# A change to a kernel

A Trainium2 kernel in raw Bass. Each change is traced through the code before it is run; then its result is given, and at the end why.

## The inputs

From the reference program:

~~~python
D_MODEL = 1024
BATCH = 1
SEQ = 1024
DEPTH = 2
CHUNK = 64
D_MIX = D_MODEL
M_HEADS = 4
M_HEAD_DIM = 128
M_WIDTH = M_HEADS * M_HEAD_DIM
CONV_K = 4
A_HEADS = 8
A_KV_HEADS = 2
A_HEAD_DIM = 64
A_WIDTH = A_HEADS * A_HEAD_DIM
A_KV_WIDTH = A_KV_HEADS * A_HEAD_DIM
WINDOW = 128
WIN_CHUNKS = WINDOW // CHUNK
ROPE_THETA = 10000.0
D_FF = 4 * D_MODEL
EPS = 1e-6
SPLIT_SIZES = (M_WIDTH, M_WIDTH, M_WIDTH, M_HEADS, M_HEADS, M_WIDTH, A_WIDTH, A_KV_WIDTH, A_KV_WIDTH)
P_IN = sum(SPLIT_SIZES)
kernel_name = 'hymba_mlstm_swa_block'
_drawn_inputs = setup_inputs
def setup_inputs(seed: int = 0) -> dict:
    key = jax.random.key(seed)
    ks = jax.random.split(key, 16)
    f32 = jnp.float32
    x = jax.random.normal(ks[0], (BATCH, SEQ, D_MODEL), f32)
    norm1_g = 1.0 + 0.02 * jax.random.normal(ks[1], (DEPTH, D_MODEL), f32)
    w_in = jax.random.normal(ks[2], (DEPTH, D_MODEL, P_IN), f32) * D_MODEL ** -0.5
    conv_w = jax.random.normal(ks[3], (DEPTH, CONV_K, 2 * M_WIDTH), f32) * CONV_K ** -0.5
    conv_b = 0.02 * jax.random.normal(ks[4], (DEPTH, 2 * M_WIDTH), f32)
    i_bias = 0.1 * jax.random.normal(ks[5], (DEPTH, M_HEADS), f32)
    f_bias = jnp.broadcast_to(jnp.linspace(3.0, 6.0, M_HEADS, dtype=f32), (DEPTH, M_HEADS)) + 0.1 * jax.random.normal(ks[6], (DEPTH, M_HEADS), f32)
    gate_b = jnp.concatenate([i_bias, f_bias], axis=-1)
    mlstm_norm_g = 1.0 + 0.02 * jax.random.normal(ks[7], (DEPTH, M_WIDTH), f32)
    q_norm_g = 1.0 + 0.02 * jax.random.normal(ks[8], (DEPTH, A_HEAD_DIM), f32)
    k_norm_g = 1.0 + 0.02 * jax.random.normal(ks[9], (DEPTH, A_HEAD_DIM), f32)
    sinks = 0.5 * jax.random.normal(ks[10], (DEPTH, A_HEADS), f32)
    w_out = jax.random.normal(ks[11], (DEPTH, D_MIX, D_MODEL), f32) * D_MIX ** -0.5
    norm2_g = 1.0 + 0.02 * jax.random.normal(ks[12], (DEPTH, D_MODEL), f32)
    w_ff1 = jax.random.normal(ks[13], (DEPTH, D_MODEL, D_FF), f32) * D_MODEL ** -0.5
    w_ff2 = jax.random.normal(ks[14], (DEPTH, D_FF, D_MODEL), f32) * D_FF ** -0.5
    return {'x': x, 'norm1_g': norm1_g, 'w_in': w_in, 'conv_w': conv_w, 'conv_b': conv_b,
            'gate_b': gate_b, 'mlstm_norm_g': mlstm_norm_g, 'q_norm_g': q_norm_g, 'k_norm_g': k_norm_g,
            'sinks': sinks, 'w_out': w_out, 'norm2_g': norm2_g, 'w_ff1': w_ff1, 'w_ff2': w_ff2}
def setup_inputs(seed=0):
    import zlib
    import numpy as np
    out = dict(_drawn_inputs(seed))
    spreads = {}
    factors = {'norm1_g': 3.334,
     'conv_b': 6.906,
     'mlstm_norm_g': 5.852,
     'q_norm_g': 8.0,
     'k_norm_g': 8.0,
     'sinks': 8.0}
    for name, (base, spread) in spreads.items():
        noise = np.random.default_rng([zlib.crc32(name.encode()), seed]).standard_normal(out[name].shape)
        drawn = base * np.exp(spread * noise) if base else spread * noise
        out[name] = __import__('jax').numpy.asarray(drawn.astype(out[name].dtype))
    for name, factor in factors.items():
        out[name] = (out[name] * factor).astype(out[name].dtype)
    return out
~~~

## The kernel

This version passes the check below. Parts that the changes do not touch are left out, as marked.

~~~python
import math
from contextlib import ExitStack
import concourse.bass as bass
from concourse import mybir
F32 = mybir.dt.float32
F32R = mybir.dt.float32r
BF16 = mybir.dt.bfloat16
ALU = mybir.AluOpType
ACT = mybir.ActivationFunctionType
AX = mybir.AxisListType
P = 128
D = 1024
S = 1024
DEPTH = 2
NT = S // P
KT = D // P
MH = 4
AH, KVH, DH = 8, 2, 64
TAPS = 4
FF = 4 * D
CH = FF // 256
EPS = 1e-6
UA, UB, UC, UF = 10, 12, 8, 4 * CH
U = UA + UB + UC + UF
GW = 258
# ... lines 26 to 29 left out
RING = 4
def trunk_kernel(nc, x, wtoken, wstream, rows, norm_g, cols, rope, consts, selector, out):
    LN_KAPPA = math.log(4.0 * math.sqrt(P))
    es = ExitStack()
    with es:
        def sem(name):
            return es.enter_context(nc.semaphore(name))
# ... lines 37 to 51 left out
        woh = wide_w("woh", [P, KT, D], F32R)
        wol = wide_w("wol", [P, KT, D], F32R)
        xs = Region(wide.at)("xs", [P, NT, D], F32)
        qk_r = Region(wide.at)
        qkT = qk_r("qkT", [P, NT, 2 * MH, P], F32)
        ring_r = Region(qk_r.at)
        raw = [ring_r(f"raw{s}", [P, 4 * GW], F32) for s in range(RING)]
# ... lines 59 to 65 left out
        ident = keep("ident", [P, P], F32)
# ... lines 67 to 119 left out
        gst = [tc(f"gst{b}", [P, MH, P], F32) for b in range(2)]
# ... lines 121 to 139 left out
        kTs = tr_("kTs", [P, MH, P], F32)
        kwn = tr_("kwn", [P, MH, P], F32)
        hn = tr_("hn", [P, MH, P], F32)
        mixf = tr_("mixf", [P, MH, P], F32)
# ... lines 144 to 152 left out
        ybuf = [tn(f"y{b}", [P, D], F32) for b in range(2)]
        junk = tn("junk", [P, D], F32)
        assert tn.at <= nc.sbuf_usable_end
        ps = es.enter_context(nc.psum_tensor("ps", [P, 8, 512], F32))
        G, SB, TB, OB = 0, 2, 4, 6
        zD = nc.dram_tensor("zD", [NT, P, ZW], F32, kind="Internal").ap()
        xD = nc.dram_tensor("xD", [NT, P, D], F32, kind="Internal").ap()
# ... lines 160 to 163 left out
        s_pass = sem("s_pass")
        s_x0 = [sem(f"s_x0{t}") for t in range(NT)]
        s_const = sem("s_const")
        s_par = sem("s_par")
        s_gain = sem("s_gain")
        s_raw = [sem(f"s_raw{s}") for s in range(RING)]
        w_hi, w_lo = sem("w_hi"), sem("w_lo")
        p_pe, p_act, p_dve, p_pool, p_sp = [sem(f"p_{n}") for n in ("pe", "act", "dve", "pool", "sp")]
        s_castb, s_half, s_mult = sem("s_castb"), sem("s_half"), sem("s_mult")
        n_ss, n_v, n_rs, n_y, n_tr, n_hi, n_lo = [sem(f"n_{n}") for n in ("ss", "v", "rs", "y", "tr", "hi", "lo")]
        s_spill = sem("s_spill")
        a_gN, a_abs, a_exp, a_ln, a_logf = [sem(f"a_{n}") for n in ("gN", "abs", "exp", "ln", "logf")]
        a_b, a_bN, a_aN, a_row, a_rz, a_del, a_scan = [sem(f"a_{n}") for n in ("b", "bN", "aN", "row", "rz", "del", "scan")]
        a_min, a_eM, a_eR, a_neg, a_mn, a_em, a_emN = [sem(f"a_{n}") for n in ("min", "eM", "eR", "neg", "mn", "em", "emN")]
        a_done, a_ev = sem("a_done"), sem("a_ev")
        a_out = [sem(f"a_out{b}") for b in range(4)]
        b_zq = [sem(f"b_zq{b}") for b in range(2)]
        b_gt = sem("b_gt")
        b_sq, b_ss, b_v10, b_rs, b_rc, b_rsn, b_add, b_rq = [sem(f"b_{n}") for n in ("sq", "ss", "v10", "rs", "rc", "rsn", "add", "rq")]
        b_v = [sem(f"b_v{b}") for b in range(2)]
        b_one = sem("b_one")
        b_qkt, b_qS, b_k, b_kp, b_sc, b_mx, b_nm, b_sk = [sem(f"b_{n}") for n in ("qkt", "qS", "k", "kp", "sc", "mx", "nm", "sk")]
        b_p, b_es, b_pt, b_pa, b_pd, b_pv, b_den, b_rd, b_ctx, b_ct, b_at = [
            sem(f"b_{n}") for n in ("p", "es", "pt", "pa", "pd", "pv", "den", "rd", "ctx", "ct", "at")]
        b_ao = [sem(f"b_ao{b}") for b in range(2)]
        b_go = [sem(f"b_go{b}") for b in range(2)]
# ... lines 190 to 196 stand in the diff
        c_ht, c_mix, c_mh, c_ml, c_op, c_x, c_ah, c_al = [sem(f"c_{n}") for n in ("ht", "mix", "mh", "ml", "op", "x", "ah", "al")]
        f_u, f_rel, f_uh, f_ub, f_ul, f_y, f_acc = [sem(f"f_{n}") for n in ("u", "rel", "uh", "ub", "ul", "y", "acc")]
        s_out = sem("s_out")
        PHASES = 4
        def alone(eng):
            eng.sem_inc(s_pass, 1)
# ... lines 203 to 210 left out
        def _(sp):
            def unit_a(l, n, slot):
                sp.wait_ge(w_lo, l * U + max(n + 1, RING))
                sp.dma_start(raw[slot][:], wtoken[l, n]).then_inc(s_raw[slot], 16)
            def unit(l, n, slot):
                sp.wait_ge(w_lo, l * U + (n + 1))
                sp.dma_start(raw[slot][:, 0:D], wstream[l, n - UA]).then_inc(s_raw[slot], 16)
            with sp.Fori(0, DEPTH) as l:
# ... lines 219 to 227 left out
                with sp.Fori(0, NT) as t:
                    sp.dma_start(xD[t], xs[:, t, :]).then_inc(s_spill, 16)
                for n in range(RING, UA):
# ... lines 231 to 237 left out
                for p in range(3):
                    unit(l, UA + p, (2 + p) % RING)
                sp.wait_ge(s_spill, (l + 1) * (16 * NT))
                barrier(sp, p_sp, (p_pe, p_act, p_dve, p_pool), l * PHASES + 1)
                def load_v(i, a, first):
                    sp.dma_start(v1[a][:, :, 0:DH], zD[i, :, ZA + 640:ZV].rearrange("p (g d) -> p g d", d=DH)).then_inc(b_v[a], 16)
                    sp.dma_start(v0[a][0:64, :, 0:DH], zD[i, 0:64, ZA + 640:ZV].rearrange("p (g d) -> p g d", d=DH)).then_inc(b_v[a], 16)
                    if not first:
                        sp.dma_start(v0[a][64:128, :, 0:DH], zD[i - 1, 64:128, ZA + 640:ZV].rearrange("p (g d) -> p g d", d=DH)
                                     ).then_inc(b_v[a], 16)
                def load_b(j, last):
                    if not last:
# ... lines 250 to 256 left out
                        for k in range(3):
                            s = (2 + k) % RING
                            sp.wait_ge(w_lo, l * U + (j * 3 + k) + (UA + RING + 1))
                            sp.dma_start(raw[s][:, 0:D], wstream[l, j * 3 + (k + 3)]).then_inc(s_raw[s], 16)
                        for a in range(2):
# ... lines 262 to 267 stand in the diff
                        sp.dma_start(gD[j, :, x * 512:(x + 1) * 512], acc[x][:]).then_inc(b_go[x], 16)
                load_v(0, 0, True)
                load_v(1, 1, False)
# ... lines 271 to 278 stand in the diff
                def load_c(j, first):
                    for p in range(2):
                        i = j * 2 + p
                        if not first:
                            sp.wait_ge(c_kv, l * NT + (i - 1))
                            sp.wait_ge(c_mix, l * NT + (i - 1))
# ... lines 285 to 289 left out
                                     ).then_inc(c_in[p], 16)
                        sp.dma_start(gst[p][:], gD[:, :, bass.ds(i * P, P)].rearrange("h p t -> p h t")
                                     ).then_inc(c_in[p], 16)
                        sp.dma_start(att[p][:], aD[i].rearrange("p (h d) -> p h d", h=MH)).then_inc(c_in[p], 16)
                        sp.dma_start(xt[p][:], xD[i]).then_inc(c_in[p], 16)
                load_c(0, True)
                for k in range(RING, UC):
                    unit(l, UA + UB + k, (1 + k) % RING)
                with sp.Fori(1, NT // 2) as j:
                    load_c(j, False)
                sp.dma_start(gB[:], norm_g[l, 1].partition_broadcast(P)).then_inc(s_gain, 16)
                for k in range(RING):
                    unit(l, UA + UB + UC + k, (1 + k) % RING)
                barrier(sp, p_sp, (p_pe, p_act, p_dve, p_pool), l * PHASES + 3)
                with sp.Fori(1, CH) as c:
                    for k in range(RING):
                        sp.wait_ge(w_lo, l * U + (c * RING + k) + (UA + UB + UC + 1))
                        sp.dma_start(raw[(1 + k) % RING][:, 0:D], wstream[l, (c * RING + k) + (UB + UC)]
                                     ).then_inc(s_raw[(1 + k) % RING], 16)
                barrier(sp, p_sp, (p_pe, p_act, p_dve, p_pool), l * PHASES + 4)
# ... lines 310 to 314 left out
        slotC = [UC // RING] * RING
        slotF = [CH] * RING
        per_layer = [slotA[s] + slotB[s] + slotC[s] + slotF[s] for s in range(RING)]
        def landed(eng, l, slot, before, use):
            eng.wait_ge(s_raw[slot], (l * (16 * per_layer[slot]) + use * 16) + 16 * (before + 1))
        @block.scalar
        def _(act):
            def split_a(l, slot, before, use):
                landed(act, l, slot, before, use)
                nc.scalar.copy(whi[slot][:], raw[slot][:]).then_inc(w_hi, 1)
            def split_hi(l, slot, before, use, dst):
                landed(act, l, slot, before, use)
                nc.scalar.copy(dst, raw[slot][:, 0:D]).then_inc(w_hi, 1)
# ... lines 328 to 331 left out
            def norm_hi(nb, t):
                act.wait_ge(n_tr, nb * NT + (t + 1 + 2))
                bank = (TB, OB)[t % 2]
# ... lines 335 to 337 left out
            act.dma_start(ident[:], consts[0]).then_inc(s_const, 16)
# ... lines 339 to 344 left out
            nc.scalar.copy(identb[:], ident[:]).then_inc(s_castb, 1)
            nc.scalar.copy(maskb[:], zst[0][:, 0:P]).then_inc(s_castb, 1)
            with act.Fori(0, DEPTH) as l:
# ... lines 348 to 404 left out
                def step_b(j, last):
# ... lines 406 to 408 left out
                    def copy_q(a):
                        act.wait_ge(b_qkt, T[a] + 1)
                        act.wait_ge(b_sc, T[a] + 1)
                        nc.scalar.copy(qS[:], ps[:, TB, :]).then_inc(b_qS, 1)
# ... lines 413 to 434 left out
                    def copy_pT(a):
                        act.wait_ge(b_pt, T[a] + 2)
                        act.wait_ge(b_pv, T[a] + 1)
                        nc.scalar.copy(pT[:, 0:4, :].rearrange("p h k -> p (h k)"), ps[:, TB, :]).then_inc(b_pa, 1)
                    def store_ctx(a):
                        act.wait_ge(b_ct, T[a] + 1)
                        act.wait_ge(b_ao[1 - a], (l * 4 + j) * 16 + 16 * a + 1)
                        nc.scalar.copy(atb[:], ps[:, TB, :]).then_inc(b_at, 1)
                        act.wait_ge(b_at, T[a] + 2)
                        act.dma_start(aD[j * 2 + a], atb[:]).then_inc(b_ao[a], 16)
                    def split(k, jj):
                        s = (2 + k) % RING
                        act.wait_ge(b_g, l * 24 + jj * 6 + (2 * k + 2 - 6))
                        split_hi(l, s, slotA[s], jj, whi[s][:, 0:D])
# ... lines 449 to 453 left out
                    if not last:
                        split(0, j + 1)
                    copy_pT(1); ev_conv(2)
                    if not last:
# ... lines 458 to 460 left out
                    if not last:
# ... lines 462 to 466 left out
                step_b(0, False)
                with act.Fori(1, MH - 1) as j:
                    step_b(j, False)
                step_b(MH - 1, True)
# ... lines 471 to 480 stand in the diff
                    for h in range(MH):
                        e = nc.scalar.activation(pc[:, h, :], ps[:, SB, h * P:(h + 1) * P], ACT.Exp,
                                                 bias=aN[:, bass.ds(i * MH + h, 1)])
                    e.then_inc(c_p, 1)
# ... lines 485 to 500 stand in the diff
                    s = (1 + k) % RING
                    split_hi(l, s, slotA[s] + slotB[s] + slotC[s], 0, whi[s][:, 0:D])
                square(nb, 0); square(nb, 1)
                first_unit(0)
# ... lines 505 to 520 left out
                def split_f(c, k):
# ... lines 522 to 526 left out
                    split_hi(l, s, slotA[s] + slotB[s] + slotC[s], c, whi[s][:, 0:D])
                relu(0, 0); relu(0, 1)
                relu(0, 2); relu(0, 3)
                with act.Fori(1, CH) as c:
# ... lines 531 to 537 left out
        def _(pool):
            pool.sem_inc(w_lo, RING)
            nc.gpsimd.memset(half[:], -0.5).then_inc(s_half, 1)
            pool.wait_ge(s_half, 1)
            def lo(l, n, slot, hi_ap, lo_ap):
                pool.wait_ge(w_hi, l * U + n + 1)
                nc.gpsimd.tensor_tensor(lo_ap, raw[slot][:, 0:D], hi_ap.bitcast(F32), ALU.subtract).then_inc(w_lo, 1)
            def scale(nb, t):
                pool.wait_ge(n_ss, nb * NT + (t + 2))
                alone(pool)
                nc.gpsimd.tensor_scalar(ssA[:, t:t + 1], ssA[:, t:t + 1], 1.0 / D, EPS, ALU.mult, ALU.add).then_inc(n_v, 1)
# ... lines 549 to 562 left out
            with pool.Fori(0, DEPTH) as l:
                def tables(a, T, n):
                    pool.wait_ge(b_zq[a], n * 32 + 32)
                    pool.wait_ge(b_rc, T + 1)
                    for m in range(2):
                        g = rowp[:, m * DH:(m + 1) * DH].rearrange("p (a d) -> p a d", a=2)
                        cosb = ropeT[a][:, 0:32].unsqueeze(1).to_broadcast([P, 2, 32])
                        nc.gpsimd.tensor_tensor(gcs[a][:, m, 0, :].rearrange("p (a d) -> p a d", a=2), g, cosb, ALU.mult)
                        nc.gpsimd.tensor_tensor(gcs[a][:, m, 1, 0:32], rowp[:, m * DH + 32:m * DH + 64], ropeT[a][:, 64:96], ALU.mult)
                        e = nc.gpsimd.tensor_tensor(gcs[a][:, m, 1, 32:64], rowp[:, m * DH:m * DH + 32], ropeT[a][:, 32:64], ALU.mult)
                    e.then_inc(b_gt, 1)
                def swapped(a, T):
                    pool.wait_ge(b_gt, T + 1)
                    pool.wait_ge(b_add, T + 1)
                    for m, c0, nh in ((0, 0, AH), (1, 512, KVH)):
                        z3 = zq[a][:, c0:c0 + nh * DH].rearrange("p (h d) -> p h d", d=DH)
                        o3 = rsn[:, c0:c0 + nh * DH].rearrange("p (h d) -> p h d", d=DH)
                        for d0, d1 in ((0, 32), (32, 0)):
                            e = nc.gpsimd.tensor_tensor(
                                o3[:, :, d0:d0 + 32], z3[:, :, d1:d1 + 32],
                                gcs[a][:, m, 1, d0:d0 + 32].unsqueeze(1).to_broadcast([P, nh, 32]), ALU.mult)
                    e.then_inc(b_rsn, 1)
                def roots(a, T):
                    pool.wait_ge(b_ss, T + 1)
                    alone(pool)
                    nc.gpsimd.tensor_scalar(ssb[a][:], ssb[a][:], 1.0 / DH, EPS, ALU.mult, ALU.add).then_inc(b_v10, 1)
                    pool.wait_ge(b_v10, T + 1)
                    nc.gpsimd.tensor_tensor(rsb[a][:], ssb[a][:], half[:, 0:1].to_broadcast([P, 10]), ALU.pow).then_inc(b_rs, 1)
                def unit_a(n):
                    pool.wait_ge(w_hi, l * U + (n + 1))
                    nc.gpsimd.tensor_tensor(wlo[n % RING][:], raw[n % RING][:], whi[n % RING][:].bitcast(F32), ALU.subtract).then_inc(w_lo, 1)
                scales_and_units(l * 2, unit_a)
                for n in range(RING, UA):
# ... lines 596 to 600 left out
                lo(l, UA, 2, whi[2][:, 0:D], wlo[2][:, 0:D])
                lo(l, UA + 1, 3, whi[3][:, 0:D], wlo[3][:, 0:D])
                swapped(1, l * NT + 1)
                lo(l, UA + 2, 0, whi[0][:, 0:D], wlo[0][:, 0:D])
                barrier(pool, p_pool, (p_pe, p_sp, p_dve, p_act), l * PHASES + 1)
                def step_b(j, last):
                    if not (isinstance(j, int) and j == 0):
                        lo(l, j * 3 + (UA + 2), 0, whi[0][:, 0:D], wlo[0][:, 0:D])
                    if not last:
                        T, n = l * NT + (j * 2 + 2), l * 4 + j + 1
                        tables(0, T, n); tables(1, T + 1, n)
                        lo(l, j * 3 + (UA + 3), 2, whi[2][:, 0:D], wlo[2][:, 0:D])
                        swapped(0, T)
                        roots(0, T); roots(1, T + 1)
                        lo(l, j * 3 + (UA + 4), 3, whi[3][:, 0:D], wlo[3][:, 0:D])
                        swapped(1, T + 1)
                step_b(0, False)
                with pool.Fori(1, MH - 1) as j:
# ... lines 619 to 638 stand in the diff
                with pool.Fori(1, CH) as c:
                    for k in range(RING):
                        s = (1 + k) % RING
                        lo(l, c * 4 + (FB + k), s, whi[s][:, 0:D], wlo[s][:, 0:D])
                barrier(pool, p_pool, (p_pe, p_sp, p_dve, p_act), l * PHASES + 4)
        @block.tensor
        def _(pe):
            pe.sem_inc(n_tr, 2)
            for s_ in (b_sc, b_pt, b_pv):
                pe.sem_inc(s_, 1)
            pe.sem_inc(c_op, 2)
            def norm_t(nb, t):
                bank = (TB, OB)[t % 2]
                pe.wait_ge(n_y, nb * NT + (t + 1))
                pe.wait_ge(n_lo, nb * NT + (t + 1))
                for k in range(KT):
                    mm = pe.transpose(ps[:, bank + k // 4, (k % 4) * P:(k % 4) * P + P], ybuf[t % 2][:, k * P:(k + 1) * P], ident[:])
                mm.then_inc(n_tr, 1)
            def three(out_ap, pairs):
                n = 3 * len(pairs)
                c = 0
                for lh, ll, rh, rl in pairs:
                    for a, b in ((lh, rh), (lh, rl), (ll, rh)):
                        mm = pe.matmul(out_ap, a, b, start=(c == 0), stop=(c == n - 1))
                        c += 1
                return mm
            pe.wait_ge(s_const, 64)
            with pe.Fori(0, DEPTH) as l:
# ... lines 667 to 674 left out
                def group(g, s0):
                    pe.wait_ge(w_lo, l * U + g * 2 + (2 + RING))
# ... lines 677 to 680 left out
                pe.wait_ge(w_lo, l * U + (2 + RING))
# ... lines 682 to 689 left out
                def rows_t():
                    pe.wait_ge(a_aN, l + 1)
                    pe.wait_ge(n_lo, l * (2 * NT) + (NT + 2))
                    for t in range(NT):
                        pe.matmul(ps[0:MH, SB + t // 4, (t % 4) * P:(t % 4) * P + P], bN[:, t * MH:(t + 1) * MH], ident[:], start=True, stop=True)
                        mm = pe.matmul(ps[0:MH, TB + t // 4, (t % 4) * P:(t % 4) * P + P], aN[:, t * MH:(t + 1) * MH], ident[:], start=True, stop=True)
                    mm.then_inc(a_row, 1)
                def rows_m():
                    pe.wait_ge(a_neg, l + 1)
                    for t in range(NT):
                        mm = pe.matmul(ps[:, OB + 1, 64 + t * MH:64 + (t + 1) * MH], Mneg[:, t * P:(t + 1) * P], ident[0:MH, 0:MH], start=True, stop=True)
                    mm.then_inc(a_mn, 1)
# ... lines 702 to 709 left out
                def step_b(j):
                    T = [l * NT + j * 2, l * NT + (j * 2 + 1)]
                    H = l * 24 + j * 6
                    def big(x):
                        k3 = x // 2
                        s = (2 + k3) % RING
                        if x % 2 == 0:
                            pe.wait_ge(w_lo, l * U + j * 3 + (UA + k3 + 1 + RING))
                        pe.wait_ge(b_ev, H + (x + 1))
                        c = (x % 2) * 512
                        mm = three(ps[:, G + x % 2, :],
# ... lines 721 to 723 left out
                    def qk_t(a):
# ... lines 725 to 732 left out
                        for m in range(5):
                            mm = pe.transpose(ps[:, TB + m // 4, (m % 4) * P:(m % 4) * P + P],
                                              rq[:, m].rearrange("p a d -> p (a d)"), ident[:])
                        mm.then_inc(b_qkt, 1)
                    def scores(a):
# ... lines 738 to 741 left out
                        for h in range(AH):
# ... lines 743 to 745 left out
                            mm = pe.matmul(ps[64:128, SB + h // 4, m * P:(m + 1) * P], qS[b0:b0 + DH, m * P + 64:(m + 1) * P],
                                           kown[a][b0:b0 + DH, :], start=True, stop=True)
                        mm.then_inc(b_sc, 1)
                    def p_t(a):
# ... lines 750 to 757 left out
                        for h in range(AH):
                            mm = pe.transpose(ps[:, TB + h // 4, (h % 4) * P:(h % 4) * P + P], pr[:, h, :], ident[:])
                        mm.then_inc(b_pt, 1)
                    def pv(a):
# ... lines 762 to 768 left out
                        for h in range(AH):
                            o = (h % 4) * (DH + 2)
                            pe.matmul(ps[0:64, OB + h // 4, o:o + DH + 1], pT[:, h, 0:64], v0[a][:, h // 4, :], start=True, stop=True)
                            mm = pe.matmul(ps[64:128, OB + h // 4, o:o + DH + 1], pT[:, h, 64:128], v1[a][:, h // 4, :], start=True, stop=True)
                        mm.then_inc(b_pv, 1)
                    def c_t(a):
# ... lines 775 to 777 left out
                        for m in range(4):
                            mm = pe.transpose(ps[:, TB, m * P:(m + 1) * P], ctxb[:, m * P:(m + 1) * P], ident[:])
                        mm.then_inc(b_ct, 1)
# ... lines 781 to 786 left out
                with pe.Fori(0, MH) as j:
                    step_b(j)
                barrier(pe, p_pe, (p_act, p_sp, p_dve, p_pool), l * PHASES + 2)
                def project(T, p, n):
# ... lines 791 to 795 left out
                    mm = three(ps[:, G + n, :], [(mxh[p][:, k, :], mxl[p][:, k, :], woh[:, k, n * 512:(n + 1) * 512], wol[:, k, n * 512:(n + 1) * 512])
                                                     for k in range(KT)])
                    if n == 1:
                        mm.then_inc(c_op, 1)
                def step_c(j, p, first):
                    i = j * 2 + p
                    T = l * NT + i
                    if not first:
                        pe.wait_ge(c_up, T)
                    pe.matmul(ps[:, SB, :], identb[:], maskb[:].unsqueeze(1).to_broadcast([P, MH, P]), start=True, stop=False)
                    for h in range(MH):
                        pe.matmul(ps[:, SB, h * P:(h + 1) * P], sel[:, h * P:(h + 1) * P], Mneg[:, bass.ds(i * P, P)], start=False, stop=(h == MH - 1))
                    for h in range(MH):
# ... lines 809 to 820 stand in the diff
                    if not first:
                        project(T - 1, 1 - p, 0)
                    pe.wait_ge(c_qe, T + 1)
                    pe.wait_ge(c_wd, T + 1)
                    pe.wait_ge(c_in[p], (l * 4 + j) * 64 + 64)
                    pe.wait_ge(c_one, l * 2 + 2)
                    pe.wait_ge(c_z, l + 1)
                    if not first:
                        pe.wait_ge(c_up, T)
                        pe.wait_ge(c_hn, T)
                    for h in range(MH):
                        o = (h % 2) * (P + 2)
                        pe.matmul(ps[:, OB + h // 2, o:o + P + 1], qe[:, h, :], Cst[:, h, 0:P + 1], start=True, stop=False)
                        mm = pe.matmul(ps[:, OB + h // 2, o:o + P + 1], wd[:, h, :], vaug[p][:, h, 0:P + 1], start=False, stop=True)
                    mm.then_inc(c_num, 1)
                    pe.wait_ge(c_kw, T + 1)
                    pe.wait_ge(c_p, T + 1)
                    pe.wait_ge(c_scl, T + 1)
                    for h in range(MH):
                        o = (h % 2) * (P + 2)
                        mm = pe.matmul(ps[:, SB + h // 2, o:o + P + 1], kwn[:, h, :], vaug[p][:, h, 0:P + 1], start=True, stop=True)
                    mm.then_inc(c_kv, 1)
                    if not first:
                        project(T - 1, 1 - p, 1)
# ... lines 845 to 851 stand in the diff
                step_c(0, 1, False)
                with pe.Fori(1, NT // 2) as j:
                    step_c(j, 0, False)
                    step_c(j, 1, False)
                project(l * NT + (NT - 1), 1, 0)
                project(l * NT + (NT - 1), 1, 1)
                barrier(pe, p_pe, (p_act, p_sp, p_dve, p_pool), l * PHASES + 3)
                nb = l * 2 + 1
                FB = UA + UB + UC
                def hidden_quarter(q, a):
                    o = q * 256
                    mm = three(ps[:, (q // 2) * 2 + a, (q % 2) * 256:(q % 2) * 256 + 256],
                               [(whi[1 + a][:, k * P:(k + 1) * P], wlo[1 + a][:, k * P:(k + 1) * P], hTh[:, k, o:o + 256], hTl[:, k, o:o + 256])
                                for k in range(KT)])
                    if q % 2 == 1:
                        mm.then_inc(f_u, 1)
                def mlp(c, first):
                    if first:
# ... lines 870 to 873 left out
                        for q in range(4):
                            pe.wait_ge(n_lo, nb * NT + (2 * q + 2 + 2))
                            for a in range(2):
                                if q == 0:
                                    pe.wait_ge(w_lo, l * U + (FB + a + 1 + RING))
# ... lines 879 to 881 left out
                    else:
                        for k in range(4):
# ... lines 884 to 886 left out
                            if k < 2:
                                pe.wait_ge(w_lo, l * U + c * 4 + (FB + k + 1 + RING))
                            pe.wait_ge(f_ub, n - 3 + 2)
                            mm = three(ps[:, k, :],
                                       [(whi[s][:, q * P:(q + 1) * P], wlo[s][:, q * P:(q + 1) * P], hTh[:, q, o:o + 512], hTl[:, q, o:o + 512])
                                        for q in range(KT)])
                            mm.then_inc(f_u, 1)
                    pe.wait_ge(w_lo, l * U + c * 4 + (FB + 4 + RING))
                    for t in range(NT):
# ... lines 896 to 898 left out
                        for n in range(2):
                            y = l * (16 * CH) + c * 16 + (t * 2 + n)
                            pe.wait_ge(f_acc, y + 1)
                            mm = three(ps[:, 4 + (t * 2 + n) % 4, :],
                                           [(Uh[:, a, t * P:(t + 1) * P], Ul[:, a, t * P:(t + 1) * P],
                                             whi[(3 + a) % 4][:, n * 512:(n + 1) * 512], wlo[(3 + a) % 4][:, n * 512:(n + 1) * 512]) for a in range(2)])
                            mm.then_inc(f_y, 1)
# ... lines 906 to 910 left out
        def _(dve):
            V = nc.vector
            dve.sem_inc(n_lo, 2)
            dve.sem_inc(n_ss, 1)
            dve.sem_inc(a_ev, 2)
            for b in range(4):
                dve.sem_inc(a_out[b], 1)
            for s_ in (b_add, b_rq, b_cv, b_ctx, b_at, b_pa, b_pd, b_p, c_x):
                dve.sem_inc(s_, 1)
            for b in range(2):
                dve.sem_inc(b_ao[b], 1)
                dve.sem_inc(b_go[b], 1)
            for s_ in (b_si, b_ev, b_rc, b_den, f_ub):
                dve.sem_inc(s_, 2)
            dve.sem_inc(b_one, 1)
            dve.sem_inc(f_acc, 4)
            def scale(nb, t):
# ... lines 928 to 931 left out
                V.scalar_tensor_tensor(ybuf[t % 2][:], xs[:, t, :], rsA[:, t:t + 1], gB[:], ALU.mult, ALU.mult).then_inc(n_y, 1)
            def norm_lo(nb, t):
                bank = (TB, OB)[t % 2]
                dve.wait_ge(n_hi, nb * NT + (t + 1))
                V.tensor_tensor(hTl[:, :, t * P:(t + 1) * P], ps[:, bank:bank + 2, :].rearrange("p b (k c) -> p (b k) c", c=P),
                                hTh[:, :, t * P:(t + 1) * P].bitcast(F32), ALU.subtract).then_inc(n_lo, 1)
# ... lines 938 to 945 left out
            with dve.Fori(0, DEPTH) as l:
# ... lines 947 to 1024 left out
                def step_b(j, first, last):
# ... lines 1026 to 1028 left out
                    def keys(a):
# ... lines 1030 to 1033 left out
                        if first and a == 0:
                            V.tensor_copy(kw0[:, 64:128], ps[:, TB + 1, 0:64]).then_inc(b_kp, 1)
# ... lines 1036 to 1048 left out
                    def copy_pT(a):
                        dve.wait_ge(b_pt, T[a] + 2)
                        dve.wait_ge(b_pv, T[a] + 1)
                        V.tensor_copy(pT[:, 4:8, :].rearrange("p h k -> p (h k)"), ps[:, TB + 1, :]).then_inc(b_pd, 1)
                    def context(a):
# ... lines 1054 to 1063 left out
                        V.tensor_tensor(ctxb[:].rearrange("p (b h d) -> p b h d", b=2, d=DH), o4[:, :, :, 0:DH],
                                        rden[:].rearrange("p (b h) -> p b h", b=2).unsqueeze(3).to_broadcast([P, 2, 4, DH]), ALU.mult).then_inc(b_ctx, 1)
                    def conv(x):
# ... lines 1067 to 1075 left out
                        V.tensor_scalar(a_, st[:, 3 + o:3 + o + 512], w[3], bias, ALU.mult, ALU.add).then_inc(b_c1, 1)
                        dve.wait_ge(b_c1, W + (x + 1))
                        V.scalar_tensor_tensor(a_, st[:, 2 + o:2 + o + 512], w[2], a_, ALU.mult, ALU.add).then_inc(b_c2, 1)
                        dve.wait_ge(b_c2, W + (x + 1))
                        V.scalar_tensor_tensor(a_, st[:, 1 + o:1 + o + 512], w[1], a_, ALU.mult, ALU.add).then_inc(b_c3, 1)
                        dve.wait_ge(b_c3, W + (x + 1))
                        V.scalar_tensor_tensor(a_, st[:, o:o + 512], w[0], a_, ALU.mult, ALU.add).then_inc(b_cv, 1)
                    def silu(x):
# ... lines 1084 to 1086 left out
                        V.scalar_tensor_tensor(qkT[:, o:o + 4, hd, :], th[x % 2][:].rearrange("p (t c) -> p t c", c=P), 1.0,
                                               acc[x % 2][:].rearrange("p (t c) -> p t c", c=P), ALU.add, ALU.mult).then_inc(b_si, 1)
                    def gate(x):
                        dve.wait_ge(b_ev, H + (x + 1 + 2))
                        dve.wait_ge(b_si, H + (x + 1))
                        V.tensor_scalar(acc[x % 2][:], th[x % 2][:], 1.0, pcol[:, bass.ds(j + 40, 1)], ALU.add, ALU.mult).then_inc(b_gs, 1)
                        dve.wait_ge(b_gs, (l * 4 + j) * 2 + (x - 3))
                        dve.sem_inc(b_si, 1)
# ... lines 1095 to 1101 left out
                    if not last:
                        ssq(0, T[0] + 2)
                    silu(2); conv(3)
                    if not last:
                        ssq(1, T[1] + 2)
                    silu(3); gate(4)
                    if not last:
# ... lines 1109 to 1111 left out
                with dve.Fori(1, MH - 1) as j:
                    step_b(j, False, False)
                step_b(MH - 1, False, True)
                barrier(dve, p_dve, (p_act, p_sp, p_pe, p_pool), l * PHASES + 2)
                for b in range(2):
# ... lines 1117 to 1128 stand in the diff
                    V.tensor_copy(scl[:].unsqueeze(2), ps[:, SB + 1, :].rearrange("p (h c) -> p h c", c=P)[:, :, P - 1:P]).then_inc(c_scl, 1)
                    V.tensor_tensor(qe[:], ps[:, SB + 1, :].rearrange("p (h c) -> p h c", c=P), qkT[:, i, 0:MH, :], ALU.mult).then_inc(c_qe, 1)
                    dve.wait_ge(c_st, T + 1)
                    dve.wait_ge(c_p, T + 1)
                    V.tensor_tensor(wd[:], ps[:, TB, :].rearrange("p (h c) -> p h c", c=P), pc[:], ALU.mult).then_inc(c_wd, 1)
                    dve.wait_ge(c_kt, T + 1)
                    V.tensor_tensor(kwn[:], ps[:, TB + 1, :].rearrange("p (h c) -> p h c", c=P), pc[:, :, P - 1:P].to_broadcast([P, MH, P]), ALU.mult).then_inc(c_kw, 1)
# ... lines 1136 to 1139 left out
                    V.scalar_tensor_tensor(dm[:], dn[:], -1.0, dn[:], ALU.mult, ALU.max).then_inc(c_dm, 1)
# ... lines 1141 to 1145 left out
                    V.tensor_tensor(r2[:], rr[:], rr[:], ALU.mult).then_inc(c_r2, 1)
                    dve.wait_ge(c_r2, T + 1)
                    dve.wait_ge(c_sq, T + 1)
                    V.tensor_tensor(vv[:], r2[:], ssc[:], ALU.mult).then_inc(c_vv, 1)
                    dve.wait_ge(c_kv, T + 1)
                    for h in range(MH):
                        o = (h % 2) * (P + 2)
                        e = V.scalar_tensor_tensor(Cst[:, h, 0:P + 1], Cst[:, h, 0:P + 1], scl[:, h:h + 1],
                                                   ps[:, SB + h // 2, o:o + P + 1], ALU.mult, ALU.add)
                    e.then_inc(c_up, 1)
                    dve.wait_ge(c_rs, T + 1)
                    V.scalar_tensor_tensor(fsc[:], rr[:], 0.5, rsc[:], ALU.mult, ALU.mult).then_inc(c_f, 1)
                    dve.wait_ge(c_f, T + 1)
                    if not first:
# ... lines 1160 to 1183 stand in the diff
                def mlp(c):
                    for k in range(4):
                        n = l * (4 * CH) + c * 4 + k
                        b = k % 2
                        dve.wait_ge(f_rel, n + 1)
                        V.tensor_tensor(ubf[b][:], ps[:, k, :], rel[b][:], ALU.mult).then_inc(f_ub, 1)
                        dve.wait_ge(f_ub, n + 1 + 2)
                        dve.wait_ge(f_uh, n + 1)
                        V.tensor_tensor(Ul[:, k % 2, (k // 2) * 512:(k // 2) * 512 + 512], ubf[b][:],
                                        Uh[:, k % 2, (k // 2) * 512:(k // 2) * 512 + 512].bitcast(F32), ALU.subtract).then_inc(f_ul, 1)
# ... lines 1194 to 1197 left out
                with dve.Fori(0, CH) as c:
                    mlp(c)
                barrier(dve, p_dve, (p_act, p_sp, p_pe, p_pool), l * PHASES + 4)
def kernel(**inputs):
# ... lines 1202 to 1214 left out
    token = np.concatenate([win[:, :, m3:m3 + 8], win[:, :, aq:aq + 768], win[:, :, 1024:m3], np.zeros((L, D, ZW - ZV - 512), np.float32)], axis=2)
# ... lines 1216 to 1219 left out
    units.append(wout.reshape(L, KT, P, D))
    for c in range(CH):
        units += [channel_unit(wf1, c * 256), channel_unit(wf1, c * 256 + P)]
        units.append(wf2[:, c * 256:(c + 1) * 256].reshape(L, 2, P, D))
    wstream = np.ascontiguousarray(np.concatenate(units, axis=1))
# ... lines 1225 to 1246 left out
~~~

## The check

Each version is built for the chip and then run in the instruction-level simulator with its race detector on. The run must end, and the outputs must be finite and agree with the reference within bounds. A version can fail by a data race, a semaphore race, a deadlock, NaN or inf, wrong values, a read of memory that it has not written, or a refusal by the build. The simulator fills memory that was never written with NaN and refuses most reads of bytes that still belong to an earlier tile. The race detector takes semaphore waits and drains, with what follows from them, as order. Queue order serves between TensorE's matmuls and transposes, except in the row-tile case below; on another engine it does not order a compute instruction's write after an earlier compute instruction's read, whatever the distance. It also counts as data races, when nothing orders them, two engines on one PSUM bank and 32-partition quadrant, reads included; two matmuls from different row tiles of one tiling mode into one bank and quadrant; and two Pool instructions in which different Q7 cores both read or both write the same 16 partitions, the cores being counted from each operand's start partition. A wait on an engine's compute instruction covers its earlier compute instructions. Most reads of SBUF or PSUM bytes last written under another tensor's name are refused, padding included.

## Change 1, to the kernel above

~~~diff
--- before.py
+++ after.py
@@ -190,7 +190,7 @@
         b_g, b_ev, b_c1, b_c2, b_c3, b_cv, b_th, b_si, b_gs, b_pad = [
             sem(f"b_{n}") for n in ("g", "ev", "c1", "c2", "c3", "cv", "th", "si", "gs", "pad")]
         c_in = [sem(f"c_in{b}") for b in range(2)]
-        c_one, c_z = sem("c_one"), sem("c_z")
+        c_one, c_z, c_wl = sem("c_one"), sem("c_z"), sem("c_wl")
         c_bc, c_st, c_kt, c_ks, c_p, c_qe, c_wd, c_kw, c_scl = [sem(f"c_{n}") for n in ("bc", "st", "kt", "ks", "p", "qe", "wd", "kw", "scl")]
         c_num, c_kv, c_up, c_dn, c_dm, c_dx, c_rr, c_r2, c_vv, c_sq, c_v2, c_rs, c_f, c_hn = [
             sem(f"c_{n}") for n in ("num", "kv", "up", "dn", "dm", "dx", "rr", "r2", "vv", "sq", "v2", "rs", "f", "hn")]
@@ -262,6 +262,9 @@
                             sp.wait_ge(b_pv, l * NT + j * 2 + (a + 2))
                             alone(sp)
                             load_v(j * 2 + (a + 2), a, False)
+                    else:
+                        for k in range(RING):
+                            unit(l, UA + UB + k, (1 + k) % RING)
                     for x in range(2):
                         sp.wait_ge(b_gs, (l * 4 + j) * 2 + (x + 1))
                         alone(sp)
@@ -271,8 +274,6 @@
                 with sp.Fori(0, MH - 1) as j:
                     load_b(j, False)
                 load_b(MH - 1, True)
-                for k in range(RING):
-                    unit(l, UA + UB + k, (1 + k) % RING)
                 for b in range(2):
                     sp.wait_ge(b_go[b], (l + 1) * 64 + 1)
                 barrier(sp, p_sp, (p_pe, p_act, p_dve, p_pool), l * PHASES + 2)
@@ -471,10 +472,10 @@
                 for b in range(2):
                     act.wait_ge(b_ao[b], (l + 1) * 64 + 1)
                 barrier(act, p_act, (p_pe, p_sp, p_dve, p_pool), l * PHASES + 2)
-                for k in range(UC):
+                def split_out(k):
                     s = (1 + k) % RING
                     split_hi(l, s, slotA[s] + slotB[s], k // RING, woh[:, k, :])
-                def step_c(j, p):
+                def decays(j, p):
                     i = j * 2 + p
                     T = l * NT + i
                     act.wait_ge(c_bc, T + 1)
@@ -485,16 +486,28 @@
                     act.wait_ge(c_in[p], (l * 4 + j) * 64 + 64)
                     act.wait_ge(c_op, T + 1)
                     nc.scalar.copy(mxh[p][:, 4:8, :], att[p][:]).then_inc(c_ah, 1)
+                def squares(j, p):
+                    T = l * NT + j * 2 + p
                     act.wait_ge(c_dn, T + 1)
                     for h in range(MH):
                         o = (h % 2) * (P + 2)
                         e = nc.scalar.activation(sqj[:, h, :], ps[:, OB + h // 2, o:o + P], ACT.Square, accum_out=ssc[:, h:h + 1])
                     e.then_inc(c_sq, 1)
+                def mix_hi(j, p):
+                    T = l * NT + j * 2 + p
                     act.wait_ge(c_mix, T + 1)
                     nc.scalar.copy(mxh[p][:, 0:4, :], mixf[:]).then_inc(c_mh, 1)
-                with act.Fori(0, NT // 2) as j:
-                    step_c(j, 0)
-                    step_c(j, 1)
+                for k in range(4):
+                    split_out(k)
+                decays(0, 0)
+                split_out(4); split_out(5)
+                squares(0, 0)
+                split_out(6); split_out(7)
+                mix_hi(0, 0)
+                decays(0, 1); squares(0, 1); mix_hi(0, 1)
+                with act.Fori(1, NT // 2) as j:
+                    for p in range(2):
+                        decays(j, p); squares(j, p); mix_hi(j, p)
                 barrier(act, p_act, (p_pe, p_sp, p_dve, p_pool), l * PHASES + 3)
                 nb = l * 2 + 1
                 def first_unit(k):
@@ -619,20 +632,33 @@
                     step_b(j, False)
                 step_b(MH - 1, True)
                 barrier(pool, p_pool, (p_pe, p_sp, p_dve, p_act), l * PHASES + 2)
-                for k in range(UC):
+                def lo_out(k):
                     lo(l, UA + UB + k, (1 + k) % RING, woh[:, k, :], wol[:, k, :])
-                def step_c(j, p):
+                def pass_on(n):
+                    for m in (n - 1, n):
+                        pool.wait_ge(c_wl, l * 4 + m)
+                        pool.sem_inc(w_lo, 1)
+                def att_lo(j, p):
                     T = l * NT + (j * 2 + p)
                     pool.wait_ge(c_ah, T + 1)
                     nc.gpsimd.tensor_tensor(mxl[p][:, 4:8, :], att[p][:], mxh[p][:, 4:8, :].bitcast(F32), ALU.subtract).then_inc(c_al, 1)
+                def scale_c(j, p):
+                    T = l * NT + (j * 2 + p)
                     pool.wait_ge(c_vv, T + 1)
                     alone(pool)
                     nc.gpsimd.tensor_scalar(vv[:], vv[:], 1.0 / P, EPS, ALU.mult, ALU.add).then_inc(c_v2, 1)
                     pool.wait_ge(c_v2, T + 1)
                     nc.gpsimd.tensor_tensor(rsc[:], vv[:], half[:, 0:MH], ALU.pow).then_inc(c_rs, 1)
-                with pool.Fori(0, NT // 2) as j:
-                    step_c(j, 0)
-                    step_c(j, 1)
+                lo_out(0); lo_out(1)
+                pass_on(2)
+                att_lo(0, 0)
+                lo_out(4); lo_out(5)
+                scale_c(0, 0)
+                pass_on(4)
+                att_lo(0, 1); scale_c(0, 1)
+                with pool.Fori(1, NT // 2) as j:
+                    for p in range(2):
+                        att_lo(j, p); scale_c(j, p)
                 barrier(pool, p_pool, (p_pe, p_sp, p_dve, p_act), l * PHASES + 3)
                 FB = UA + UB + UC
                 scales_and_units(l * 2 + 1, lambda k: lo(l, FB + k, (1 + k) % RING, whi[(1 + k) % RING][:, 0:D], wlo[(1 + k) % RING][:, 0:D]))
@@ -809,12 +835,11 @@
                         mm = pe.matmul(ps[:, SB + 1, h * P:(h + 1) * P], sel[:, h * P:(h + 1) * P], eRow[:, bass.ds(i * P, P)], start=True, stop=True)
                     mm.then_inc(c_bc, 1)
                     pe.wait_ge(c_ks, T + 1)
-                    if not first:
-                        pe.wait_ge(c_mix, T)
-                        pe.wait_ge(c_kw, T)
                     for h in range(MH):
                         mm = pe.matmul(ps[:, TB, h * P:(h + 1) * P], kTs[:, h, :], qkT[:, i, h, :], start=True, stop=True)
                     mm.then_inc(c_st, 1)
+                    if not first:
+                        pe.wait_ge(c_mix, T)
                     for h in range(MH):
                         mm = pe.transpose(ps[:, TB + 1, h * P:(h + 1) * P], kTs[:, h, :], ident[:])
                     mm.then_inc(c_kt, 1)
@@ -845,7 +870,7 @@
                     pe.wait_ge(c_hn, T + 1)
                     pe.wait_ge(c_wd, T + 1)
                     for h in range(MH):
-                        mm = pe.transpose(ps[:, TB, h * P:(h + 1) * P], hn[:, h, :], ident[:])
+                        mm = pe.transpose(ps[:, TB + 1, h * P:(h + 1) * P], hn[:, h, :], ident[:])
                     mm.then_inc(c_ht, 1)
                 step_c(0, 0, True)
                 pe.wait_ge(w_lo, l * U + (UA + UB + UC + RING))
@@ -1117,12 +1142,15 @@
                     V.memset(vaug[b][:, :, P:P + 1], 1.0).then_inc(c_one, 1)
                 V.memset(Cst[:], 0.0).then_inc(c_z, 1)
                 dve.wait_ge(c_z, l + 1)
-                def step_c(j, p, first):
+                def lo_out(k):
+                    dve.wait_ge(w_hi, l * U + (UA + UB + k + 1))
+                    V.tensor_tensor(wol[:, k, :], raw[(1 + k) % RING][:, 0:D], woh[:, k, :].bitcast(F32), ALU.subtract).then_inc(c_wl, 1)
+                def step_c(j, p, first, last):
                     i = j * 2 + p
                     T = l * NT + i
-                    if not first:
-                        dve.wait_ge(c_kt, T)
-                    V.tensor_copy(kTs[:], qkT[:, i, MH:2 * MH, :]).then_inc(c_ks, 1)
+                    if first:
+                        V.tensor_copy(kTs[:], qkT[:, i, MH:2 * MH, :]).then_inc(c_ks, 1)
+                        lo_out(2); lo_out(3)
                     dve.wait_ge(c_bc, T + 1)
                     if not first:
                         dve.wait_ge(c_num, T)
@@ -1160,24 +1188,30 @@
                         dve.wait_ge(c_ht, T)
                     V.tensor_tensor(hn[:].rearrange("p (b h) c -> p b h c", b=2), dd[:, :, :, 0:P],
                                     fsc[:].rearrange("p (b h) -> p b h", b=2).unsqueeze(3).to_broadcast([P, 2, 2, P]), ALU.mult).then_inc(c_hn, 1)
-                    if not first:
-                        residual(T - 1, j, p)
+                    if first:
+                        lo_out(6); lo_out(7)
                     dve.wait_ge(c_ht, T + 1)
                     dve.wait_ge(c_in[p], (l * 4 + j) * 64 + 64)
                     if not first:
                         dve.wait_ge(c_mh, T)
-                    V.tensor_tensor(mixf[:], ps[:, TB, :].rearrange("p (h c) -> p h c", c=P), gst[p][:], ALU.mult).then_inc(c_mix, 1)
+                    V.tensor_tensor(mixf[:], ps[:, TB + 1, :].rearrange("p (h c) -> p h c", c=P), gst[p][:], ALU.mult).then_inc(c_mix, 1)
+                    if not last:
+                        V.tensor_copy(kTs[:], qkT[:, i + 1, MH:2 * MH, :]).then_inc(c_ks, 1)
                     dve.wait_ge(c_mh, T + 1)
                     V.tensor_tensor(mxl[p][:, 0:4, :], mixf[:], mxh[p][:, 0:4, :].bitcast(F32), ALU.subtract).then_inc(c_ml, 1)
+                    if not first:
+                        residual(T - 1, j, p)
                 def residual(Tp, j, p):
                     dve.wait_ge(c_op, Tp + 3)
                     i1 = (j * 2 + p) - 1
                     V.tensor_tensor(xs[:, i1, :], ps[:, G:G + 2, :].rearrange("p b c -> p (b c)"), xt[1 - p][:], ALU.add).then_inc(c_x, 1)
-                step_c(0, 0, True)
-                step_c(0, 1, False)
-                with dve.Fori(1, NT // 2) as j:
-                    step_c(j, 0, False)
-                    step_c(j, 1, False)
+                step_c(0, 0, True, False)
+                step_c(0, 1, False, False)
+                with dve.Fori(1, NT // 2 - 1) as j:
+                    step_c(j, 0, False, False)
+                    step_c(j, 1, False, False)
+                step_c(NT // 2 - 1, 0, False, False)
+                step_c(NT // 2 - 1, 1, False, True)
                 residual(l * NT + (NT - 1), NT // 2, 0)
                 barrier(dve, p_dve, (p_act, p_sp, p_pe, p_pool), l * PHASES + 3)
                 norm_f(l)
~~~

### Trace

1. Hunks in order.
   - A new semaphore `c_wl`.
   - SP's first four output-projection loads move into `load_b(MH - 1, True)`, ahead of the gate stores.
   - Act splits `step_c` into `decays`, `squares` and `mix_hi`, with the eight splits interleaved.
   - Pool keeps lows 0, 1, 4, 5. `pass_on` turns `c_wl` into `w_lo` for 2, 3, 6, 7.
   - PE drops `c_kw`, moves the `c_mix` wait behind the score matmuls, and transposes `hn` into TB+1 instead of TB.
   - DVE gains `lo_out`, reads `mixf` from TB+1, prefetches `kTs`, moves `residual` to the step's end and peels the last pair.

2. SP loads. Does an early load overwrite a raw slot in use? `unit` waits `w_lo >= l*U + n + 1`. With the initial 4, this means unit n-4 is done.
   - n=22 uses slot 1, last used by unit 9.
   - n=23, 24, 25 use slots 2, 3, 0. They need units 19, 20, 21, which are exactly the last users of those slots.
   - Each low waits `w_hi`, so both readers of raw are finished.
   - `wstream[l, n - UA]` indices are unchanged.

3. Can those waits hold up the gate stores for ever? Unit 21 was loaded by `load_b(2)`. Pool takes its low first in `step_b(3)`. Act's `split(2, 3)` needs `b_g >= l*24 + 18`, which is step 2's matmuls. None of these printed waits names a step 3 gate store. The exact place of that split is left out.

4. `w_lo` in phase C, layer 0. On entry it is 4+22=26.
   - Pool lows 0 and 1 give 28, `pass_on(2)` gives 30, lows 4 and 5 give 32, and `pass_on(4)` gives 34.
   - PE waits UA+UB+UC+RING = 34 before `step_c(0, 1)`.
   - `c_wl` gains four per layer. The waits are l*4+1, 2, 3, 4, so layer 1 asks 5 to 8. The counts agree.

5. Can `pass_on(2)` raise `w_lo` before Pool's own `lo_out(1)` ends? `pool.wait_ge(c_wl, l * 4 + m)` proves only DVE's lows. DVE's low 2 waits Act's third split, not Pool. The Trainium skill's PSUM page says that a sequencer increment may fire while an earlier engine instruction is in flight. On silicon, then, 28 could be met by low 0 plus the first `sem_inc`, and SP's unit 27 could enter raw[2] during low 1's read.
   - The passing code waits on its own `b_gs` before `dve.sem_inc(b_si, 1)`, which shows the same concern.
   - In the check, a wait on an engine's compute instruction covers its earlier compute instructions. The increment stands on Pool's stream after low 1, and both increments come from that one engine. If the increment is such an instruction, SP's wait covers low 1. If it is taken as sequencer-only, the wait is ambiguous. This stays the main open risk.
   - `pass_on(4)` is firmer: `pool.wait_ge(c_v2, T + 1)` waits a Pool instruction later than low 5.

6. Deadlock trace of the first tile.
   - Act makes splits 0 to 3 from loads made in phase B.
   - Pool lows 0 and 1 release units 26 and 27. DVE lows 2 and 3 through `pass_on(2)` release 28 and 29 (thresholds 29, 30).
   - Act `decays(0, 0)` needs `c_bc`, which PE issues with no wait on later splits. `c_op` is 2 against T+1=1.
   - Splits 4 and 5 find their loads. `squares` needs `c_dn`, which DVE reaches without lows 6 and 7.
   - Pool `scale_c` follows `c_vv`. DVE writes `hn`, then waits for splits 6 and 7, which Act makes before `mix_hi`.
   - Pool's `pass_on(4)` then gives 34 and PE proceeds. DVE waits `c_mh` only after `mixf`. No cycle appears.

7. New low accesses. `wol[:, k, :]` is written by DVE for 2, 3, 6, 7 and by Pool for the rest, so the slices are disjoint. raw and woh are covered by `w_hi`, whose Act increments remain in unit order. All operands are SBUF at partition 0, in the same subtract form and bitcast as Pool used. PE's 34 comes after all eight.

8. `kTs` and `c_ks`.
   - The first step writes tile 0. Each non-last step writes i+1, so tiles 0 to 7 give eight increments per layer.
   - Static j=0, Fori j=1..2 and static j=3 cover i=0..7. The final copy reads index 7, never 8.
   - Is `kTs` still being read? DVE waited `c_ht >= T + 1` just before `mixf`. PE issued that after both `kTs` uses, so the wait covers them.

9. PSUM TB. PE's score matmuls for T now rely on `c_ks >= T + 1`. That copy comes after `mixf` of T-1, hence after the previous `wd` read of TB. Removing `c_mix` and `c_kw` leaves no gap there.

10. PSUM TB+1. Per tile the sequence is `kTs` transpose, `kwn` read, `hn` transpose, `mixf` read.
    - `c_kt` gates the `kwn` read.
    - `c_hn >= T + 1`, from a later DVE instruction, covers `kwn` before the `hn` transpose.
    - `c_ht` gates `mixf`.
    - The next `kTs` transpose waits `c_mix >= T`.
    The bank alternates cleanly.

11. `residual` at the end of step T waits `c_op >= T + 2`. The initial 2 plus T finished projections meet it, and PE makes that projection inside step T before `c_ht`. Does the later `c_x` stall PE? Residual T-2 ends DVE step T-1 and needs only earlier projections and `c_mh`, none of which comes from PE's step T. The waits guarding `xt` and the G banks are in left-out lines. The printed `c_mix >= l*NT + i - 1` never covered the residual of i-2, even in the old order, so this move removes no cover it gave.

12. `mxh[p]` still follows `c_op >= T + 1`, the projection of T-2. DVE's `mxl` follows Act's `c_mh`, and Pool's follows `c_ah`. `pc` is rewritten after `c_bc`, which follows `c_up` and therefore the earlier `kwn`.

13. Weighing. Counts, banks, the prefetch and cross-engine progress all close. The riskiest access is SP's unit 27 into raw[2] after `pass_on(2)`. It closes through Pool's ordered stream and the check's rule that a wait covers earlier instructions. If that rule does not extend to a bare `sem_inc`, a semaphore race at the threshold of 28 would be the first fault. The forecast leans narrowly to a pass.

Verdict before the run: it passes the check (chance of passing: 57 in 100).

### Result

The version failed with a semaphore race.

~~~text
SemaphoreRace: Pool (I-2511) increments semaphore 117:w_lo from 28 to 29 and is not ordered after SP (I-7095)'s wait for it >= 27, which can be met by Pool (I-2505) (incremented it to 27) and also by this update: on hardware the wait may pass after either.
~~~

## Trying a fix

Step 5 found it; the pair reported is one threshold lower: SP's 27, for unit 26, met by Pool's low 0, against the first bare `sem_inc` (28 to 29). `pass_on(2)` lacks a wait on Pool's own lows; `pass_on(4)` has one through `c_v2`. Repair: wait for 28 first.

~~~diff
--- before.py
+++ after.py
@@ -651,4 +651,5 @@
                     nc.gpsimd.tensor_tensor(rsc[:], vv[:], half[:, 0:MH], ALU.pow).then_inc(c_rs, 1)
                 lo_out(0); lo_out(1)
+                pool.wait_ge(w_lo, l * U + (UA + UB + RING + 2))
                 pass_on(2)
                 att_lo(0, 0)
~~~

On entry `w_lo` is l*U + 26, and lows 0 and 1 bring it to the 28 that Pool now awaits. Both bare increments then follow every increment that SP's waits for 27 and 28 count. Pool needs only its own issued work here, so no cycle arises. `pass_on(4)` stays ordered through `c_v2`. What remains is a fault hidden behind this one, perhaps at the moved residual, whose `xt` and bank guards stand in left-out lines. Chance of passing: 83 in 100.

The patched version passed the check.

The run confirms that Pool's own wait for 28 orders both bare increments behind lows 0 and 1, and that no second fault was hidden; the patched version was not run on a chip. The patch cures the fault and keeps the whole change. It gives up only that Pool may not go on to `pass_on(2)` and `att_lo(0, 0)` while low 1 is unfinished. `pass_on(4)` needs no such line as long as `scale_c(0, 0)` stands before it.

## Why change 1 failed

The rule that decides the case: an increment that a wait did not count is safe when it is ordered after that wait, or after the increments that the wait counted. The first bare `sem_inc` was ordered after neither. Stream order on Pool does not supply this, since by the Trainium skill's PSUM page a sequencer increment is not a completion signal for earlier engine work. With it in place of low 0, SP could overwrite `raw[1]` under that low's read. The same overwrite could happen on a chip (not run). Before the change, all eight increments were attached to Pool's own subtracts.

The trace in hindsight. Step 5 raised the right question and quoted the right line, and it even stated that the increment may fire with an earlier instruction in flight. It then set against this "a wait on an engine's compute instruction covers its earlier compute instructions" and Pool's stream order, and left the answer open. That cover holds only if a bare `sem_inc` counts as completed engine work, and the page it had just cited says that it does not.

Step 5 also looked only at 28 and `raw[2]`. The earlier wait is 27, where 26 plus one bare increment suffices with neither low done, and `raw[1]` is at risk.

Step 6's "Pool lows 0 and 1 release units 26 and 27" is right as a trace of progress, but it names only the intended producers. Step 13 took the covering argument as the answer and held that the access closes. It did name a semaphore race as the first fault if the rule failed, but at the threshold of 28.

Step 4's totals are right, but totals do not identify which increment meets a wait. Step 5's distinction for `pass_on(4)`, guarded by `c_v2`, holds, and the patched version passes with `pass_on(4)` untouched.

To carry over. When a bare sequencer increment is added to a counter that also counts engine completions, check at every threshold whether it could stand in for an unfinished instruction on its own engine. A wait on another engine's semaphore does not order it after that work, unless the increments that it waits for themselves came after that work.
